# A change to a kernel

A Trainium2 kernel in raw Bass. Each change is traced through the code before it is run; then its result is given, and at the end why.

## The reference

~~~python
import math
import jax, jax.numpy as jnp
from jax import lax
import numpy as np
D_MODEL = 1024
BATCH = 1
SEQ = 256
DEPTH = 2
CHUNK = 64
N_MIXERS = 2
D_FF = 2816
PLE_DIM = 256
S5_GROUP = 16
S5_GROUPS = D_MODEL // S5_GROUP
S5_STATE = 64
SB_HEAD_DIM = 64
SB_HEADS = D_MODEL // SB_HEAD_DIM
Q_BLOCK = 128
N_A = (DEPTH + 1) // 2
N_B = DEPTH // 2
EPS = 1e-6
DT_MIN = 1e-3
DT_MAX = 1e-1
kernel_name = 'hybrid_s5_stickbreaking_macaron'
def rmsnorm(x, g):
    xf = x.astype(jnp.float32)
    y = xf * lax.rsqrt(jnp.mean(xf * xf, axis=-1, keepdims=True) + EPS)
    return (y * g.astype(jnp.float32)).astype(x.dtype)
def swiglu(x, w1, w3, w2):
    return (jax.nn.silu(x @ w1) * (x @ w3)) @ w2
def _cmul(ar, ai, br, bi):
    return ar * br - ai * bi, ar * bi + ai * br
def _s5_combine(e1, e2):
    a1r, a1i, b1r, b1i = e1
    a2r, a2i, b2r, b2i = e2
    ar, ai = _cmul(a2r, a2i, a1r, a1i)
    cr, ci = _cmul(a2r, a2i, b1r, b1i)
    return ar, ai, cr + b2r, ci + b2i
def s5_mixer(h, w_in, a_re, a_im, log_dt, b_re, b_im, c_re, c_im, d_skip, w_glu):
    bsz, seq_len, _ = h.shape
    f32 = jnp.float32
    u = h @ w_in
    ug = u.astype(f32).reshape(bsz, seq_len, S5_GROUPS, S5_GROUP)
    lam_re = jnp.minimum(a_re.astype(f32), -1e-4)
    lam_im = a_im.astype(f32)
    dt = jnp.exp(log_dt.astype(f32))[:, None]
    mag = jnp.exp(lam_re * dt)
    abar_re = mag * jnp.cos(lam_im * dt)
    abar_im = mag * jnp.sin(lam_im * dt)
    den = lam_re * lam_re + lam_im * lam_im
    nr = abar_re - 1.0
    ni = abar_im
    fr = (nr * lam_re + ni * lam_im) / den
    fi = (ni * lam_re - nr * lam_im) / den
    bre = b_re.astype(f32)
    bim = b_im.astype(f32)
    bbar_re = fr[..., None] * bre - fi[..., None] * bim
    bbar_im = fr[..., None] * bim + fi[..., None] * bre
    bu_re = jnp.einsum('blgh,gph->blgp', ug, bbar_re)
    bu_im = jnp.einsum('blgh,gph->blgp', ug, bbar_im)
    a_seq_re = jnp.broadcast_to(abar_re, (1, seq_len, S5_GROUPS, S5_STATE))
    a_seq_im = jnp.broadcast_to(abar_im, (1, seq_len, S5_GROUPS, S5_STATE))
    _, _, s_re, s_im = lax.associative_scan(
        _s5_combine, (a_seq_re, a_seq_im, bu_re, bu_im), axis=1)
    y = (jnp.einsum('blgp,ghp->blgh', s_re, c_re.astype(f32))
         - jnp.einsum('blgp,ghp->blgh', s_im, c_im.astype(f32)))
    y = y.reshape(bsz, seq_len, D_MODEL) + d_skip.astype(f32) * u.astype(f32)
    z = jax.nn.gelu(y).astype(h.dtype)
    z_out, z_gate = jnp.split(z @ w_glu, 2, axis=-1)
    return z_out * jax.nn.sigmoid(z_gate)
def stick_breaking_mixer(h, w_qkv, w_o):
    bsz, seq_len, _ = h.shape
    qkv = (h @ w_qkv).reshape(bsz, seq_len, 3, SB_HEADS, SB_HEAD_DIM)
    q = qkv[:, :, 0].transpose(0, 2, 1, 3)
    k = qkv[:, :, 1].transpose(0, 2, 1, 3)
    v = qkv[:, :, 2].transpose(0, 2, 1, 3)
    scale = SB_HEAD_DIM ** -0.5
    outs = []
    for blk in range(seq_len // Q_BLOCK):
        start = blk * Q_BLOCK
        end = start + Q_BLOCK
        qb = q[:, :, start:end]
        kb = k[:, :, :end]
        vb = v[:, :, :end]
        z = jnp.einsum('bhqd,bhkd->bhqk', qb, kb).astype(jnp.float32) * scale
        t_pos = start + jnp.arange(Q_BLOCK)[:, None]
        s_pos = jnp.arange(end)[None, :]
        strict = s_pos < t_pos
        log_keep = jnp.where(strict, jax.nn.log_sigmoid(-z), 0.0)
        later = lax.cumsum(log_keep, axis=3, reverse=True) - log_keep
        att = jnp.where(strict, jnp.exp(jax.nn.log_sigmoid(z) + later), 0.0)
        outs.append(jnp.einsum('bhqk,bhkd->bhqd', att.astype(vb.dtype), vb))
    o = jnp.concatenate(outs, axis=2).transpose(0, 2, 1, 3).reshape(bsz, seq_len, D_MODEL)
    return o @ w_o
def setup_inputs(seed: int = 0) -> dict:
    key = jax.random.key(seed)
    ks = jax.random.split(key, 32)
    f32 = jnp.float32
    nrm = lambda k, shape, s: jax.random.normal(k, shape, f32) * s
    gain = lambda k, shape: 1.0 + 0.02 * jax.random.normal(k, shape, f32)
    d_in = D_MODEL ** -0.5
    a_im0 = math.pi * jnp.arange(S5_STATE, dtype=f32)
    return {
        'x': jax.random.normal(ks[0], (BATCH, SEQ, D_MODEL), f32),
        'p': jax.random.normal(ks[1], (DEPTH, BATCH, SEQ, PLE_DIM), f32),
        'ffn1_norm': gain(ks[2], (DEPTH, D_MODEL)),
        'ffn1_w1': nrm(ks[3], (DEPTH, D_MODEL, D_FF), d_in),
        'ffn1_w3': nrm(ks[4], (DEPTH, D_MODEL, D_FF), d_in),
        'ffn1_w2': nrm(ks[5], (DEPTH, D_FF, D_MODEL), D_FF ** -0.5),
        'mix_norm': gain(ks[6], (DEPTH, D_MODEL)),
        'ffn2_norm': gain(ks[7], (DEPTH, D_MODEL)),
        'ffn2_w1': nrm(ks[8], (DEPTH, D_MODEL, D_FF), d_in),
        'ffn2_w3': nrm(ks[9], (DEPTH, D_MODEL, D_FF), d_in),
        'ffn2_w2': nrm(ks[10], (DEPTH, D_FF, D_MODEL), D_FF ** -0.5),
        'ple_norm': gain(ks[11], (DEPTH, D_MODEL)),
        'ple_proj': nrm(ks[12], (DEPTH, PLE_DIM, D_MODEL), PLE_DIM ** -0.5),
        'ple_gate': nrm(ks[13], (DEPTH, D_MODEL, D_MODEL), d_in),
        's5_w_in': nrm(ks[14], (N_A, D_MODEL, D_MODEL), d_in),
        's5_a_re': -0.5 + 0.01 * jax.random.normal(ks[15], (N_A, S5_GROUPS, S5_STATE), f32),
        's5_a_im': a_im0 + 0.01 * jax.random.normal(ks[16], (N_A, S5_GROUPS, S5_STATE), f32),
        's5_log_dt': jax.random.uniform(ks[17], (N_A, S5_GROUPS), f32,
                                        math.log(DT_MIN), math.log(DT_MAX)),
        's5_b_re': nrm(ks[18], (N_A, S5_GROUPS, S5_STATE, S5_GROUP), (2 * S5_GROUP) ** -0.5),
        's5_b_im': nrm(ks[19], (N_A, S5_GROUPS, S5_STATE, S5_GROUP), (2 * S5_GROUP) ** -0.5),
        's5_c_re': nrm(ks[20], (N_A, S5_GROUPS, S5_GROUP, S5_STATE), S5_STATE ** -0.5),
        's5_c_im': nrm(ks[21], (N_A, S5_GROUPS, S5_GROUP, S5_STATE), S5_STATE ** -0.5),
        's5_d': jax.random.normal(ks[22], (N_A, D_MODEL), f32),
        's5_w_glu': nrm(ks[23], (N_A, D_MODEL, 2 * D_MODEL), d_in),
        'sb_w_qkv': nrm(ks[24], (N_B, D_MODEL, 3 * D_MODEL), d_in),
        'sb_w_o': nrm(ks[25], (N_B, D_MODEL, D_MODEL), d_in),
        'final_norm': gain(ks[26], (D_MODEL,)),
    }
def reference(x, p, ffn1_norm, ffn1_w1, ffn1_w3, ffn1_w2, mix_norm, ffn2_norm,
              ffn2_w1, ffn2_w3, ffn2_w2, ple_norm, ple_proj, ple_gate,
              s5_w_in, s5_a_re, s5_a_im, s5_log_dt, s5_b_re, s5_b_im,
              s5_c_re, s5_c_im, s5_d, s5_w_glu, sb_w_qkv, sb_w_o, final_norm):
    h = x
    for i in range(DEPTH):
        h = h + 0.5 * swiglu(rmsnorm(h, ffn1_norm[i]), ffn1_w1[i], ffn1_w3[i], ffn1_w2[i])
        hn = rmsnorm(h, mix_norm[i])
        j = i // N_MIXERS
        if i % N_MIXERS == 0:
            m = s5_mixer(hn, s5_w_in[j], s5_a_re[j], s5_a_im[j], s5_log_dt[j],
                         s5_b_re[j], s5_b_im[j], s5_c_re[j], s5_c_im[j],
                         s5_d[j], s5_w_glu[j])
        else:
            m = stick_breaking_mixer(hn, sb_w_qkv[j], sb_w_o[j])
        h = h + m
        h = h + 0.5 * swiglu(rmsnorm(h, ffn2_norm[i]), ffn2_w1[i], ffn2_w3[i], ffn2_w2[i])
        gate = jax.nn.sigmoid(rmsnorm(h, ple_norm[i]) @ ple_gate[i])
        h = h + (p[i].astype(h.dtype) @ ple_proj[i]) * gate
    return rmsnorm(h, final_norm)
_drawn_inputs = setup_inputs
def setup_inputs(seed=0):
    import zlib
    import numpy as np
    out = dict(_drawn_inputs(seed))
    spreads = {}
    factors = {'ffn1_norm': 5.244,
     'mix_norm': 12.838,
     'ffn2_norm': 6.251,
     'ple_norm': 64.0,
     's5_a_re': 64.0,
     's5_b_re': 3.119,
     's5_b_im': 3.188,
     's5_c_re': 3.149,
     's5_c_im': 3.158,
     'final_norm': 7.837}
    for name, (base, spread) in spreads.items():
        noise = np.random.default_rng([zlib.crc32(name.encode()), seed]).standard_normal(out[name].shape)
        drawn = base * np.exp(spread * noise) if base else spread * noise
        out[name] = __import__('jax').numpy.asarray(drawn.astype(out[name].dtype))
    for name, factor in factors.items():
        out[name] = (out[name] * factor).astype(out[name].dtype)
    return out
~~~

## The kernel

This version passes the check below. Parts that the changes do not touch are left out, as marked.

~~~python
from contextlib import ExitStack
import concourse.bass as bass
from concourse import mybir
F32 = mybir.dt.float32
F32R = mybir.dt.float32r
BF16 = mybir.dt.bfloat16
ALU = mybir.AluOpType
ACT = mybir.ActivationFunctionType
P = 128
EPS = 1e-6
HALF = [0, 0, 1, 0, 1, 0, 1, 0, 1, 0]
TURN = 6.28125, 0.0019354820251464844, -1.7484556e-07
# ... lines 13 to 17 left out
        self.n0 = first_chunk
        self.u = operand
        self.f = ffn
        self.e = gates
        self.q = ples
CHUNKS = {"ffn1": 66, "ffn2": 66, "s5": 24, "attn": 32, "ple": 10, "final": 0}
SETS = {"ffn1": 1, "ffn2": 1, "s5": 2, "attn": 2, "ple": 1, "final": 0}
KINDS = [("ffn1", 0), ("s5", 0), ("ffn2", 0), ("ple", 0), ("ffn1", 1), ("attn", 1), ("ffn2", 1), ("ple", 1), ("final", 1)]
FFN_IN_TWO = 68
def plan(kinds):
    stages, n, u, f, e, q = [], 0, 0, 0, 0, 0
    for index, (kind, layer) in enumerate(kinds):
        stages.append(Stage(kind, layer, index, n, u, f, e, q))
        e, q = e + 4 * (kind in ("s5", "ple")), q + (kind == "ple")
        n, u, f = n + CHUNKS[kind], u + SETS[kind], f + (kind[:3] == "ffn")
        if kind[:3] == "ffn" and index:
            n += FFN_IN_TWO - CHUNKS[kind]
    return stages, n
def hybrid_trunk(nc, x, p, ffn1_norm, ffn1_w1, ffn1_w3, ffn1_w2, mix_norm, ffn2_norm, ffn2_w1, ffn2_w3, ffn2_w2,
                 ple_norm, ple_proj, ple_gate, s5_w_in, s5_a_re, s5_a_im, s5_log_dt, s5_b_re, s5_b_im,
                 s5_c_re, s5_c_im, s5_d, s5_w_glu, sb_w_qkv, sb_w_o, final_norm, out, kinds=KINDS):
    _, T, D = x.shape
    DFF = ffn1_w1.shape[2]
    KD = D // P
    TB = T // P
    NG = DFF // 256
    NB = KD // 2
    RING = 3
    stages, n_chunks = plan(kinds)
    NH, DH = 16, 64
    SCALE = DH ** -0.5
    MASKED = -1e30
    H, S = s5_b_re.shape[3], s5_b_re.shape[2]
    NQ = D // (2 * H)
    TAU, NC = 4, T // 4
    QG = 8
    STEPS = NH + 2
    DEPTH = 3
    norms = [ffn1_norm, mix_norm, ffn2_norm, ple_norm]
    norm_of = {"ffn1": 0, "s5": 1, "attn": 1, "ffn2": 2, "ple": 3}
    ffn_weights = {"ffn1": (ffn1_w1, ffn1_w3, ffn1_w2), "ffn2": (ffn2_w1, ffn2_w3, ffn2_w2)}
    with ExitStack() as ctx:
        top = [-(-nc.sbuf_base // 32) * 32]
        spot = {}
        def sb(name, shape, dt=F32, at=None):
            size = 2 if dt == BF16 else 4
            for d in shape[1:]:
                size *= d
            if at is None:
                at = top[0]
                top[0] += -(-size // 32) * 32
            spot[name] = at
            return nc.alloc_sbuf_tensor_at(name, shape, dt, offset=at)
        def sem(name):
            return ctx.enter_context(nc.semaphore(name))
        raw = sb("raw", [P, RING, 1024])
        w_hi = sb("w_hi", [P, RING, 1024], F32R)
        w_lo = sb("w_lo", [P, RING, 1024], F32R)
        xT = sb("xT", [P, KD, T])
        op_both = sb("op_both", [P, 2, KD, 2, T], F32R)
        op_hi, op_lo = op_both[:, :, :, 0, :], op_both[:, :, :, 1, :]
        squares = sb("squares", [P, 2, 2, T])
        square_sum = sb("square_sum", [P, 2, T])
        mean_sq = sb("mean_sq", [P, TB])
        r_col = sb("r_col", [P, TB])
        minus_half = sb("minus_half", [P, TB])
        r_diag = sb("r_diag", [P, TB, P])
        r_row = sb("r_row", [P, T])
        gain_rows = sb("gain_rows", [9 * KD, P])
        gain = sb("gain", [P, 9 * KD])
        a_n = sb("a_n", [P, 2, T])
        b_n = sb("b_n", [P, 2, T])
        silu = sb("silu", [P, 2, T])
        prod = sb("prod", [P, 2, T])
        g_hi = sb("g_hi", [P, 2, 2, T], F32R)
        g_lo = sb("g_lo", [P, 2, 2, T], F32R)
        rows_in = sb("rows_in", [P, TB, D], at=spot["g_hi"])
        p_rows = sb("p_rows", [P, TB, T])
        s5_rows = sb("s5_rows", [NQ, 4, P])
        skip = sb("skip", [P, NQ // 4, 2 * H], at=spot["p_rows"])
        p_hi = sb("p_hi", [P, 2, T], F32R)
# ... lines 99 to 106 stand in the diff
        zeros_b = sb("zeros_b", [P, P], BF16)
        half_1 = spot["op_both"] + 2 * KD * T * 4, spot["op_both"] + 3 * KD * T * 4
        mixer = top[0]
        w_in_state = sb("w_in_state", [P, 2, NQ, TAU, 2, H])
        w_state_out = sb("w_state_out", [P, 2, NQ, TAU + 1, 2, H])
        z_ops = sb("z_ops", [P, 2, NB, 4, T], F32R, at=spot["w_in_state"])
        turn_cos = sb("turn_cos", [P, NQ, NC])
        turn_sin = sb("turn_sin", [P, NQ, NC])
        decay = sb("decay", [P, NQ, NC])
        dense = sb("dense", [P, 2, 2, NQ * H], at=spot["turn_cos"])
        within = [sb(f"within{i}", [P, NQ // 2, P], at=half_1[1 - i]) for i in range(2)]
        x_scaled = sb("x_scaled", [P, KD, T], at=half_1[0])
        u_steps = sb("u_steps", [P, NQ, NC], at=spot["g_hi"])
        b_in = sb("b_in", [P, 2, NQ, H], at=half_1[0])
        c_in = sb("c_in", [P, 2, NQ, H], at=half_1[0] + 2 * NQ * H * 4)
        c_rows = sb("c_rows", [P, KD, 2, S], at=half_1[1])
        tmp = sb("tmp", [P, 2, NQ * 32], at=spot["decay"])
        small = sb("small", [P, 32, NQ], at=spot["p_hi"])
        scratch = sb("scratch", [P, 2, 512], at=spot["p_hi"])
        dt_rows = sb("dt_rows", [NQ, 2])
        g_all = sb("g_all", [P, 2 * NG, 2, T], F32R, at=mixer)
        low_part = sb("low_part", [P, 2, 2, T], at=mixer + 16 * NG * T)
        kT = sb("kT", [P, KD, T], at=mixer)
        qT = sb("qT", [P, KD, T], at=mixer + 4 * KD * T)
        val = sb("val", [P, TB, D], at=mixer + 8 * KD * T)
        HW = T + P
        z_abs, z_exp, z_log, drop, att = (sb(name, [P, DEPTH, HW], at=mixer + 12 * KD * T + 4 * DEPTH * HW * i)
                                           for i, name in enumerate(("z_abs", "z_exp", "z_log", "drop", "att")))
        drop_both = sb("drop_both", [P, DEPTH, 2, HW], F32R, at=mixer + 12 * KD * T + 20 * DEPTH * HW)
# ... lines 136 to 140 left out
        misc = ctx.enter_context(nc.psum_tensor("misc", [P, 512], F32))
# ... lines 142 to 148 left out
        p_landed = sem("p_landed")
        p_turned = sem("p_turned")
        p_hi_done, p_lo_done = sem("p_hi_done"), sem("p_lo_done")
        gate_taken, gate_ready, gated = sem("gate_taken"), sem("gate_ready"), sem("gated")
        masks_made = sem("masks_made")
        s5_landed, rows_spread = sem("s5_landed"), sem("rows_spread")
        s5_turned, small_ready = sem("s5_turned"), sem("small_ready")
        c_landed, b_landed = sem("c_landed"), sem("b_landed")
        c_turned, c_ready = sem("c_turned"), sem("c_ready")
        angles_ready, phasors_ready = sem("angles_ready"), sem("phasors_ready")
        pool_step = sem("pool_step")
        weights_ready = sem("weights_ready")
        dense_ready, halves_placed = sem("dense_ready"), sem("halves_placed")
        state_zeroed, state_first = sem("state_zeroed"), sem("state_first")
        turns_ready = sem("turns_ready")
        block_done, block_skip = sem("block_done"), sem("block_skip")
        block_first, block_taken = sem("block_first"), sem("block_taken")
        turned_done, turned_taken = sem("turned_done"), sem("turned_taken")
        u_scaled, u_placed = sem("u_scaled"), sem("u_placed")
        s_in_done, y_done = sem("s_in_done"), sem("y_done")
        dve_step = sem("dve_step")
        scanned, state_re, state_im = sem("scanned"), sem("state_re"), sem("state_im")
        u_turned, z_turned = sem("u_turned"), sem("z_turned")
        x_back = sem("x_back")
        gelu_done = sem("gelu_done")
        bank_taken = sem("bank_taken")
        z_done, abs_done, exp_done, log_done = sem("z_done"), sem("abs_done"), sem("exp_done"), sem("log_done")
# ... lines 176 to 181 stand in the diff
        x_new = sem("x_new")
        op_hi_done, op_lo_done = sem("op_hi_done"), sem("op_lo_done")
        squared = sem("squared")
        squares_used = sem("squares_used")
        sum_ready = sem("sum_ready")
        sum_col = sem("sum_col")
        mean_ready = sem("mean_ready")
        r_ready = sem("r_ready")
        diag_ready = sem("diag_ready")
        r_spread = sem("r_spread")
        r_row_ready = sem("r_row_ready")
        a_taken, b_taken = sem("a_taken"), sem("b_taken")
        low_copied, a_normed, down_summed = sem("low_copied"), sem("a_normed"), sem("down_summed")
        silu_done, prod_done = sem("silu_done"), sem("prod_done")
        g_hi_done, g_lo_done = sem("g_hi_done"), sem("g_lo_done")
        out_turned = sem("out_turned")
        out_rows = [sem("out_rows0"), sem("out_rows1")]
        stored = sem("stored")
        scaled = sem("scaled")
        def gain_col(st, k):
            i = (8 if st.kind == "final" else 2 * norm_of[st.kind] + st.layer) * KD + k
            return gain[:, i:i + 1]
        def a_chunk(w, half, col):
            return w[half * 512:(half + 1) * 512, col].rearrange("(k p) c -> p k c", p=P)
        def slot_a(buf, n):
            return buf[:, n % RING, :].rearrange("p (k c) -> p k c", k=4)
        GATE, OUT = 0, 1
# ... lines 209 to 252 left out
        z_bank = [misc] + [acc[b].rearrange("p a t -> p (a t)") for b in (0, 1, 3)]
        Z_BANKS = len(z_bank)
# ... lines 255 to 357 left out
        def _(pool):
            pool.memset(ident[:, :], 0.0).then_inc(ident_zeroed, 1)
            pool.memset(ones[:, :], 1.0).then_inc(consts_ready, 1)
            pool.memset(minus_half[:, :], -0.5).then_inc(consts_ready, 1)
            pool.memset(zeros_b[:, :], 0.0).then_inc(consts_ready, 1)
            pool.memset(half_pi[:, :], 1.5707963267948966).then_inc(consts_ready, 1)
            pool.wait_ge(ident_zeroed, 1)
            pool.affine_select(out=ident[:, :], in_=ident[:, :], compare_op=ALU.not_equal, fill=1.0, base=0,
                               pattern=[[-1, P]], channel_multiplier=1).then_inc(consts_ready, 1)
            def norm(v):
                last = 3 if stages[v].kind == "final" else 4
                sq = squares_used
                pool.wait_ge(squared, 4 * v + 2)
                if v:
                    pool.wait_ge(sum_col, v)
                pool.tensor_tensor(square_sum[:, :, :], squares[:, 0], squares[:, 1], ALU.add).then_inc(sq, 2)
                for b in range(2, last):
                    pool.wait_ge(sq, 4 * v + b)
                    pool.wait_ge(squared, 4 * v + b + 1)
                    pool.tensor_tensor(square_sum[:, :, :], square_sum[:, :, :], squares[:, b % 2], ALU.add)\
                        .then_inc(sq, 1)
                pool.wait_ge(sq, 4 * v + last)
                pool.tensor_tensor(square_sum[:, 0], square_sum[:, 0], square_sum[:, 1], ALU.add).then_inc(sum_ready, 1)
                if v == 0 and any(o.kind == "s5" for o in stages):
                    s5_skip()
                    pool.memset(w_state_out[:, 0, NQ // 2:], 0.0).then_inc(state_zeroed, 1)
                pool.wait_ge(mean_ready, v + 1)
                pool.tensor_tensor(r_col[:, :], mean_sq[:, :], minus_half[:, :], ALU.pow).then_inc(r_ready, 1)
# ... lines 386 to 399 stand in the diff
                    pool.wait_ge(drop_done, h + 1)
                    for c in (0, T):
                        d = drop[:, h % DEPTH, c:c + P]
                        pool.affine_select(out=d, in_=d, compare_op=ALU.is_gt, fill=0.0, base=0,
                                           pattern=[[1, P]], channel_multiplier=-1).then_inc(drop_masked, 1)
            links = [0]
            def link(ins):
                links[0] += 1
                ins.then_inc(pool_step, 1)
                pool.wait_ge(pool_step, links[0])
            def tt(o, a, b, op=ALU.mult):
                link(pool.tensor_tensor(o, a, b, op))
            def ts(o, a, m, b):
                link(pool.tensor_scalar(o, a, m, b, ALU.mult, ALU.add))
            def sm(i):
                return small[:, i, :]
            def s5_skip():
                pool.wait_ge(small_ready, 3)
                for quad in range(4):
                    r = slice(32 * quad, 32 * quad + 32)
                    link(pool.tensor_tensor(skip[r], ident[r, r].unsqueeze(1).broadcast_to([32, KD, 32]),
                                            small[r, 3, 0:KD].unsqueeze(2).broadcast_to([32, KD, 32]), ALU.mult))
            def s5_parameters():
                lam_re, lam_im, dt, skip_col, decay_log, angle, mag, cos, sin, fr, fi, t0, t1, t2 = range(14)
                A, F, E = 14, 22, 0
                pool.wait_ge(angles_ready, 2)
                pool.wait_ge(phasors_ready, 3)
                pool.wait_ge(b_landed, 16 * 2)
                pool.wait_ge(c_ready, 2)
                def product(o_re, o_im, a_re, a_im, b_re, b_im, x, y):
                    tt(x, a_re, b_re)
                    tt(y, a_im, b_im)
                    tt(o_re, x, y, ALU.subtract)
                    tt(x, a_re, b_im)
                    tt(y, a_im, b_re)
                    tt(o_im, x, y, ALU.add)
# ... lines 436 to 439 left out
                def alike(x, n):
                    return x.unsqueeze(1).broadcast_to([P, n, NQ])
                tt(a_re[1], sm(mag), sm(cos))
                tt(a_im[1], sm(mag), sm(sin))
                link(pool.tensor_scalar(sm(decay_log), a_re[1], -1.0, None, ALU.add))
                tt(sm(t0), sm(decay_log), sm(lam_re))
                tt(sm(t1), a_im[1], sm(lam_im))
                tt(sm(fr), sm(t0), sm(t1), ALU.add)
# ... lines 448 to 457 left out
                def over(x, n):
                    return x.unsqueeze(2).broadcast_to([P, NQ, n])
# ... lines 460 to 470 left out
                for tau in range(TAU):
                    dense_table(tau, f_re[TAU - 1 - tau], f_im[TAU - 1 - tau], b_in, (ALU.subtract, ALU.add))
                pool.wait_ge(state_zeroed, 4)
                for j in range(1, TAU + 1):
                    if j == TAU:
                        pool.memset(within[0][:, :, :], 0.0).then_inc(weights_ready, 1)
                    dense_table(TAU + j - 1, a_re[j], a_im[j], c_in, (ALU.add, ALU.subtract))
# ... lines 478 to 508 left out
        def _(act):
# ... lines 510 to 532 left out
            def ffn(st, nxt):
                n0, base = st.n0, NG * st.f
                def do_silu(g):
                    act.wait_ge(a_taken, base + g + 1)
                    if st.f or not isinstance(g, int) or g:
                        act.wait_ge(prod_done, base + g)
                    act.activation(silu[:, :, :], a_n[:, :, :], ACT.Silu).then_inc(silu_done, 1)
                def do_g_hi(g, half):
                    act.wait_ge(prod_done, base + g + 1)
# ... lines 542 to 596 left out
            def ffn_in_two(st, nxt):
                n0, base = st.n0, NG * st.f
# ... lines 599 to 601 left out
                for g in range(NG):
# ... lines 603 to 617 left out
                    act.wait_ge(prod_done, base + g + 1)
# ... lines 619 to 648 left out
            def s5_in():
                act.wait_ge(s5_landed, 16 * 4)
                act.activation(s5_rows[:, 2, :].rearrange("q (e p) -> q e p", e=2),
                               dt_rows[:, :].unsqueeze(2).broadcast_to([NQ, 2, S]), ACT.Copy).then_inc(rows_spread, 1)
# ... lines 653 to 665 left out
            def zero_state(i):
                half = w_state_out[:, 1, 16 * i:16 * i + 16].rearrange("p q t e h -> p (q t e h)")
                act.activation(half.rearrange("p (n c) -> p n c", c=P), zeros_b[:, :].unsqueeze(1).broadcast_to([P, 20, P]),
# ... lines 669 to 742 left out
            def attention(st, nxt):
# ... lines 744 to 757 left out
                def rounded_drop(h):
                    act.wait_ge(drop_masked, 2 * h + 2)
                    if h >= DEPTH:
                        act.wait_ge(exponent_done, h - DEPTH + 1)
                    act.activation(drop_both[:, h % DEPTH, 0], drop[:, h % DEPTH], ACT.Copy).then_inc(drop_hi_done, 1)
                def weights_of(h):
                    act.wait_ge(exponent_done, h + 1)
                    if h >= DEPTH:
                        act.wait_ge(o_done, h - DEPTH + 1)
                    act.activation(att[:, h % DEPTH], z_bank[h % Z_BANKS][:, 0:HW], ACT.Exp).then_inc(att_done, 1)
                def softplus_part(h):
                    act.wait_ge(z_done, h + 1)
                    act.activation(z_abs[:, h % DEPTH], z_bank[h % Z_BANKS][:, 0:HW], ACT.Abs).then_inc(abs_done, 1)
                    act.wait_ge(abs_done, h + 1)
                    act.activation(z_exp[:, h % DEPTH], z_abs[:, h % DEPTH], ACT.Exp, scale=-1.0).then_inc(exp_done, 1)
                    act.wait_ge(exp_done, h + 1)
                    if h >= DEPTH:
                        act.wait_ge(drop_done, h - DEPTH + 1)
                    act.activation(z_log[:, h % DEPTH], z_exp[:, h % DEPTH], ACT.Ln, bias=1.0).then_inc(log_done, 1)
                for s in range(STEPS):
                    if s % 2 == 0:
# ... lines 779 to 782 left out
                        if s < NH:
                            softplus_part(s)
                    else:
                        if s > 1:
                            weights_of(s - 2)
                        if s < NH:
# ... lines 789 to 825 left out
        def _(dve):
# ... lines 827 to 842 left out
            def stat_mean(v):
                dve.wait_ge(sum_col, v + 1)
                dve.tensor_scalar(mean_sq[:, :], stat[:, 0:TB], 1.0 / D, EPS, ALU.mult, ALU.add).then_inc(mean_ready, 1)
# ... lines 846 to 853 left out
            def residual_from_acc(v, u, f, n):
                dve.wait_ge(x_new, 4 * v)
                for b in range(NB):
                    dve.wait_ge(acc_done, NB * f + b + 1)
                    dve.scalar_tensor_tensor(out=xT[:, 2 * b:2 * b + 2, :], in0=acc[b][:, :, :], scalar=0.5,
                                             in1=xT[:, 2 * b:2 * b + 2, :], op0=ALU.mult, op1=ALU.add)\
# ... lines 860 to 878 left out
            def s5_angles():
# ... lines 880 to 883 left out
                link(dve.tensor_scalar(t0, angle, 1.0 / (2 * 3.141592653589793), ROUND, ALU.mult, ALU.add), wait=False)
                link(dve.tensor_tensor(decay_log, lam_re, dt, ALU.mult))
                link(dve.tensor_scalar(t0, t0, -ROUND, None, ALU.add))
                for part in TURN:
                    link(dve.scalar_tensor_tensor(out=angle, in0=t0, scalar=-part, in1=angle, op0=ALU.mult, op1=ALU.add))
# ... lines 889 to 891 left out
                link(dve.tensor_tensor(t1, t1, t2, ALU.add))
                dve.reciprocal(t2, t1).then_inc(angles_ready, 1)
            r_bc = r_row[:, :].unsqueeze(1).broadcast_to([P, 2, T])
            def ffn(st, nxt):
                n0, base, v = st.n0, NG * st.f, st.v
                def take_a(n, g):
                    dve.wait_ge(pe_done, n + 1)
                    if st.f or not isinstance(g, int) or g:
                        dve.wait_ge(silu_done, base + g)
                    dve.tensor_tensor(a_n[:, :, :], bank[0][:, :, :], r_bc, ALU.mult).then_inc(a_taken, 1)
                def take_b(n, g):
                    dve.wait_ge(pe_done, n + 1)
                    dve.tensor_tensor(b_n[:, :, :], bank[1][:, :, :], r_bc, ALU.mult).then_inc(b_taken, 1)
                    dve.wait_ge(silu_done, base + g + 1)
                    dve.wait_ge(b_taken, base + g + 1)
                    if st.f or not isinstance(g, int) or g:
                        dve.wait_ge(g_hi_done, base + g)
                    dve.tensor_tensor(prod[:, :, :], silu[:, :, :], b_n[:, :, :], ALU.mult).then_inc(prod_done, 1)
                def do_g_lo(g, half):
                    dve.wait_ge(g_hi_done, base + g + 1)
# ... lines 912 to 960 left out
            def ffn_in_two(st, nxt):
                n0, base, v = st.n0, NG * st.f, st.v
                normed, summed = NG * (st.f - 1), NB * (st.f - 1)
                copied = (2 * NG + NB) * (st.f - 1)
                def sum_a(g):
                    dve.wait_ge(pe_done, n0 + 4 * g + 2)
                    dve.wait_ge(low_copied, copied + 2 * g + 1)
                    dve.wait_ge(silu_done, base + g)
                    dve.tensor_tensor(a_n[:, :, :], pairs[0][:, :, 0, :], low_part[:, 0], ALU.add).then_inc(a_taken, 1)
                def norm_a(g):
                    dve.wait_ge(a_taken, base + g + 1)
                    dve.tensor_tensor(a_n[:, :, :], a_n[:, :, :], r_bc, ALU.mult).then_inc(a_normed, 1)
                def take_b(g):
                    dve.wait_ge(pe_done, n0 + 4 * g + 4)
                    dve.wait_ge(low_copied, copied + 2 * g + 2)
                    dve.tensor_tensor(b_n[:, :, :], pairs[1][:, :, 0, :], low_part[:, 1], ALU.add).then_inc(b_taken, 1)
                    dve.wait_ge(silu_done, base + g + 1)
                    dve.wait_ge(b_taken, base + g + 1)
                    dve.wait_ge(g_hi_done, base + g)
                    dve.tensor_tensor(prod[:, :, :], silu[:, :, :], b_n[:, :, :], ALU.mult).then_inc(prod_done, 1)
                def low_g(g):
                    dve.wait_ge(g_hi_done, base + g + 1)
                    dve.tensor_tensor(g_all[:, 2 * g:2 * g + 2, 1, :], prod[:, :, :], g_all[:, 2 * g:2 * g + 2, 0, :].bitcast(F32),
                                      ALU.subtract).then_inc(g_lo_done, 1)
                def residual(j):
# ... lines 986 to 988 left out
                    dve.tensor_tensor(b_n[:, :, :], y[:, :, 0, :], low_part[:, j % 2], ALU.add).then_inc(down_summed, 1)
# ... lines 990 to 994 left out
                    dve.tensor_tensor(xj, xj, b_n[:, :, :], ALU.add).then_inc(x_new, 1)
# ... lines 996 to 1030 left out
            def ple(st, nxt):
# ... lines 1032 to 1040 left out
                for j in range(NB):
# ... lines 1042 to 1052 left out
                    dve.tensor_tensor(xj, xj, b_n[:, :, :], ALU.add).then_inc(x_new, 1)
# ... lines 1054 to 1063 left out
            def s5_blocks(c):
# ... lines 1065 to 1072 left out
                if c == 0:
                    dve.wait_ge(block_done, b + 1)
                    dve.tensor_tensor(kk[:, :, 0:32], kk[:, :, 0:32], skip[:, 4 * b:4 * b + 4, :], ALU.add)\
# ... lines 1076 to 1079 left out
            def s5(st, nxt):
# ... lines 1081 to 1101 left out
                def turn_back(g):
# ... lines 1103 to 1113 left out
                    link(dve.tensor_tensor(A, A, B, ALU.add), wait=False)
                    dve.tensor_tensor(C, C, E, ALU.subtract).then_inc(x_back, 1)
                def scan(g):
                    cos, sin, fall = tables(g)
                    dve.wait_ge(dve_step, links[0])
                    dve.tensor_tensor_scan(B, fall, A, 0.0, ALU.mult, ALU.add).then_inc(scanned, 1)
                    dve.wait_ge(x_back, g + 1)
                    dve.tensor_tensor_scan(E, fall, C, 0.0, ALU.mult, ALU.add).then_inc(scanned, 1)
# ... lines 1122 to 1130 left out
                    dve.tensor_tensor(s_im, A, C, ALU.add).then_inc(state_im, 1)
                for i in range(24):
# ... lines 1133 to 1137 left out
                    if i >= 8:
                        which, j, half = GLU[i - 8]
                        if half and which == OUT:
# ... lines 1141 to 1149 left out
                            dve.tensor_tensor(xj, xj, b_n[:, :, :], ALU.add).then_inc(x_new, 1)
                split(n0 + 26)
                op_low(v, u, NB - 1)
            def attention(st, nxt):
# ... lines 1154 to 1160 left out
                    else:
                        op = dve.tensor_tensor(dst, bank[0][:, :, :], r_bc, ALU.mult)
                    op.then_inc(bank_taken, 2)
                def take_out(j):
                    xj = xT[:, 2 * j:2 * j + 2, :]
                    dve.wait_ge(x_new, 4 * nxt.v)
                    dve.tensor_tensor(xj, xj, out_bank[j][:, :, :], ALU.add).then_inc(x_new, 1)
                split(n0 + 3)
                split(n0 + 4)
                stat_mean(st.v)
                stat_diag(st.v)
                split(n0 + 5)
                stat_row(st.v)
                for n in range(n0 + 6, n0 + 12):
                    split(n)
                dve.wait_ge(r_row_ready, st.v + 1)
                dve.wait_ge(bank_taken, 8)
                take_kq(0, 0)
                split(n0 + 12)
                split(n0 + 13)
                take_kq(0, 1)
                def low_drop(h):
                    dve.wait_ge(drop_hi_done, h + 1)
                    dve.tensor_tensor(drop_both[:, h % DEPTH, 1], drop[:, h % DEPTH],
                                      drop_both[:, h % DEPTH, 0].bitcast(F32), ALU.subtract).then_inc(drop_lo_done, 1)
                def drop_of(h):
                    dve.wait_ge(log_done, h + 1)
                    if h >= DEPTH:
# ... lines 1189 to 1194 stand in the diff
                            take_kq((s - 1) // 4 + 1, (s - 1) // 2 % 2)
                        if s:
                            low_drop(s - 1)
# ... lines 1198 to 1208 stand in the diff
                            dve.tensor_tensor(op_lo[:, HALF[o_set], j, :], o_bank, op_hi[:, HALF[o_set], j, :].bitcast(F32),
                                              ALU.subtract).then_inc(op_lo_done, 1)
                for j in range(NB):
                    dve.wait_ge(pe_done, n0 + 29 + j)
                    take_out(j)
                    split(n0 + 31 + j)
                    op_low(nxt.v, nxt.u, j)
            for b in range(NB):
                dve.wait_ge(x_turned, b + 1)
                dve.tensor_copy(xT[:, 2 * b:2 * b + 2, :], acc[b][:, :, :]).then_inc(x_new, 1)
            split(0)
            dve.wait_ge(gain_ready, 1)
            op_low(0, 0, 0)
            op_low(0, 0, 1)
            split(1)
            op_low(0, 0, 2)
            op_low(0, 0, 3)
            for st, nxt in zip(stages, stages[1:] + [None]):
                if st.kind[:3] == "ffn":
                    (ffn_in_two if st.v else ffn)(st, nxt)
                if st.kind == "s5":
                    s5(st, nxt)
                if st.kind == "ple":
                    ple(st, nxt)
                if st.kind == "attn":
                    attention(st, nxt)
                if st.kind == "final":
# ... lines 1236 to 1243 left out
        def _(pe):
# ... lines 1245 to 1408 left out
                    for kind, *which in BETWEEN.get((i, k), []):
                        work[kind](*which)
                def at(i):
                    h = 4 * (i % 2) if i < 8 else 4 * GLU[i - 8][2]
                    hooks = {h + k: lambda k=k: between(i, k) for k in range(4)}
                    if i == 1:
                        hooks = {h + 3: lambda: stat_sum(st.v)}
                    if i == 2:
                        hooks = {h + 1: lambda: stat_spread(st.v)}
                    return hooks
                for i in range(24):
                    n = n0 + i
                    if i < 8:
                        if i >= 4 and i % 2 == 0:
                            pe.wait_ge(u_placed, i // 2 - 1)
                        chunk_a(n, n % RING, i % 2, bank[i // 2 % 2], u, ready=i >= 2,
                                hooks=at(i))
                    else:
                        which, j, half = GLU[i - 8]
                        if which == GATE and j < 2 and half == 0:
                            pe.wait_ge(u_placed, 3 + j)
                        if (which, j) in ((OUT, 1), (GATE, 2)) and half == 0:
                            pe.wait_ge(x_back, 4)
                        pe.wait_ge(op_lo_done, KD * (u + 1) + 4 * (half + 1))
                        o = glu_bank[which][j]
                        if j == NB - 1:
                            o = o.rearrange("p (k t) -> p k t", k=2)
                        chunk_a(n, n % RING, half, o, u + 1, hooks=at(i))
# ... lines 1437 to 1450 stand in the diff
                    pe.wait_ge(op_lo_done, KD * o_set[0] + j)
                for first in (True, False):
                    for h in (2 * j, 2 * j + 1):
                        oh = o_bank[DH * (h % 2):DH * (h % 2) + DH, :]
                        if first:
                            pe.matmul(oh, val[:, 0, h * DH:(h + 1) * DH], att[:, h % DEPTH, 0:T], start=True, stop=True,
                                      skip_group_check=True)
                        else:
                            mm = pe.matmul(oh[:, P:T], val[:, 1, h * DH:(h + 1) * DH], att[:, h % DEPTH, T:HW], start=False,
                                           stop=True, skip_group_check=True)
                mm.then_inc(o_done, 2)
            def scores(j):
                pe.wait_ge(bank_taken, 8 + 4 * (j // 2 + 1))
                if 2 * j >= Z_BANKS:
                    pe.wait_ge(att_done, 2 * j + 2 - Z_BANKS)
                for first in (True, False):
                    for h in (2 * j, 2 * j + 1):
                        zb, rows = z_bank[h % Z_BANKS], slice(DH * (h % 2), DH * (h % 2) + DH)
                        if first:
                            pe.matmul(zb[:, 0:T], kT[rows, j, 0:P], qT[rows, j, :], start=True, stop=True,
                                      skip_group_check=True)
                        else:
                            mm = pe.matmul(zb[:, T:HW], kT[rows, j, P:T], qT[rows, j, P:T], start=False, stop=True,
                                           skip_group_check=True)
                mm.then_inc(z_done, 2)
            def middle(s):
                if s % 2 == 0:
                    scores(s // 2)
                elif s >= 3:
                    weighted_sums((s - 3) // 2)
            o_set = [0]
            def attention(st):
# ... lines 1483 to 1511 left out
                for s in range(STEPS):
# ... lines 1513 to 1520 left out
                    elif s == 15:
                        pe.wait_ge(att_done, 13)
# ... lines 1523 to 1530 left out
                    if 0 < s <= NH:
# ... lines 1532 to 1540 left out
            def ffn_in_two(st, nxt):
                n0, base, v, u = st.n0, NG * st.f, st.v, st.u
# ... lines 1543 to 1557 left out
                for g in range(NG):
                    n = n0 + 4 * g
                    if g:
                        pe.wait_ge(a_taken, base + g)
# ... lines 1562 to 1572 left out
                    else:
                        pe.wait_ge(b_taken, base + g)
                        for half in range(2):
                            up(n + 2 + half, 1, half)
                for j in range(NB):
                    h = j % 2
                    if j < 2:
                        pe.wait_ge((a_taken, b_taken)[h], base + NG)
                    else:
                        pe.wait_ge(down_summed, 2 * (NB * (st.f - 1) + j - 2) + 1)
                    for c in range(6):
# ... lines 1584 to 1586 left out
                        for kk in kks:
                            f = 4 * c + kk
                            if j == 0 and f % 2 == 0:
                                pe.wait_ge(g_lo_done, base + f // 2 + 1)
# ... lines 1591 to 1603 left out
            def ffn(st, nxt):
                n0, base, v, u = st.n0, NG * st.f, st.v, st.u
# ... lines 1606 to 1638 left out
                if st.f:
                    pe.wait_ge(b_taken, base)
# ... lines 1641 to 1648 left out
                def whole(g):
                    n, s = g * 6 + (n0 - 2), n0 + 4
                    pe.wait_ge(a_taken, g + base)
                    up(n, s, 0)
                    pe.wait_ge(b_taken, g + base)
                    up(n + 2, s + 2, 1)
                    pe.wait_ge(g_lo_done, g + base)
                    down(n + 4, s + 4, 0)
                with pe.Fori(1, NG - peeled(nxt)) as g:
                    whole(g)
                for g in range(NG - peeled(nxt), NG):
                    whole(g)
                n = n0 + 6 * (NG - 1) - 2
                pe.wait_ge(g_lo_done, base + NG)
                pe.wait_ge(lo_done, n + 8)
                for m in range(KD):
                    for j in range(2):
                        mm = down_tile(n + 6, m, j, 1)
                    if m % 2:
                        mm.then_inc(acc_done, 1)
                pe.matmul(bank[0][:, 0, 0:2], zeros_b[:, :], zeros_b[:, 0:2], start=True, stop=True).then_inc(pe_done, 2)
            pe.wait_ge(consts_ready, 5)
            pe.wait_ge(rows_landed, 16 * TB)
            for k in range(KD):
                for tb in range(TB):
                    mm = pe.transpose(acc[k // 2][:, k % 2, tb * P:(tb + 1) * P], rows_in[:, tb, k * P:(k + 1) * P],
                                      ident[:, :])
                if k % 2:
                    mm.then_inc(x_turned, 1)
# ... lines 1678 to 1684 stand in the diff
                if st.kind == "s5":
                    s5(st)
                if st.kind == "ple":
                    ple(st)
                if st.kind == "attn":
                    attention(st)
                if st.kind == "final":
                    for j in range(NB):
                        if j == NB - 1:
                            last_sum(st.v)
                        pe.wait_ge(scaled, 2 * j + 2)
                        pe.wait_ge(gate_taken, 4 * st.q - 2 + min(j, 2))
                        for tb in range(TB):
                            for k in range(2):
                                mm = pe.transpose(acc[j][:, tb, k * P:(k + 1) * P], x_scaled[:, 2 * j + k, tb * P:(tb + 1) * P],
                                                  ident[:, :])
                        mm.then_inc(out_turned, 1)
_INS = ['x', 'p', 'ffn1_norm', 'ffn1_w1', 'ffn1_w3', 'ffn1_w2', 'mix_norm', 'ffn2_norm', 'ffn2_w1', 'ffn2_w3',
        'ffn2_w2', 'ple_norm', 'ple_proj', 'ple_gate', 's5_w_in', 's5_a_re', 's5_a_im', 's5_log_dt', 's5_b_re',
        's5_b_im', 's5_c_re', 's5_c_im', 's5_d', 's5_w_glu', 'sb_w_qkv', 'sb_w_o', 'final_norm']
_OUTS = [((1, 256, 1024), 'float32')]
def kernel(**inputs):
    import numpy as _np
    import concourse.bacc as _bacc
    from concourse import mybir as _mybir
    from concourse.bass_utils import run_bass_kernel_spmd as _run
    nc = _bacc.Bacc("TRN2", target_bir_lowering=False, num_devices=1)
    arrays, args = {}, []
# ... lines 1713 to 1723 left out
~~~

## The check

Each version is built for the chip and then run in the instruction-level simulator with its race detector on. The run must end, and the outputs must be finite and agree with the reference within bounds. A version can fail by a data race, a semaphore race, a deadlock, NaN or inf, wrong values, a read of memory that it has not written, or a refusal by the build. The simulator fills memory that was never written with NaN and refuses most reads of bytes that still belong to an earlier tile. The race detector takes semaphore waits and drains, with what follows from them, as order. Queue order serves between TensorE's matmuls and transposes, except in the row-tile case below; on another engine it does not order a compute instruction's write after an earlier compute instruction's read, whatever the distance. It also counts as data races, when nothing orders them, two engines on one PSUM bank and 32-partition quadrant, reads included; two matmuls from different row tiles of one tiling mode into one bank and quadrant; and two Pool instructions in which different Q7 cores both read or both write the same 16 partitions, the cores being counted from each operand's start partition. A wait on an engine's compute instruction covers its earlier compute instructions. Most reads of SBUF or PSUM bytes last written under another tensor's name are refused, padding included.

## Change 1, to the kernel above

~~~diff
--- before.py
+++ after.py
@@ -99,8 +99,7 @@
         p_lo = sb("p_lo", [P, 2, T], F32R)
         minus_tri = sb("minus_tri", [P, P], F32R)
         minus_ones = sb("minus_ones", [P, P], F32R)
-        ident_b = sb("ident_b", [P, P], BF16)
-        masked_b = sb("masked_b", [P, P], BF16)
+        later_keys = sb("later_keys", [P, P])
         ident = sb("ident", [P, P])
         ones = sb("ones", [P, P])
         half_pi = sb("half_pi", [P, 1])
@@ -176,6 +175,7 @@
         drop_done, drop_masked = sem("drop_done"), sem("drop_masked")
         drop_hi_done, drop_lo_done = sem("drop_hi_done"), sem("drop_lo_done")
         exponent_done, att_done, o_done = sem("exponent_done"), sem("att_done"), sem("o_done")
+        z_masked = sem("z_masked")
         gain_turned = sem("gain_turned")
         gain_ready = sem("gain_ready")
         acc_done = sem("acc_done")
@@ -386,14 +386,11 @@
             pool.wait_ge(consts_ready, 5)
             pool.memset(minus_tri[:, :].bitcast(F32), -1.0).then_inc(masks_made, 1)
             pool.memset(minus_ones[:, :].bitcast(F32), -1.0).then_inc(masks_made, 1)
-            pool.memset(ident_b[:, :], 0.0).then_inc(masks_made, 1)
-            pool.memset(masked_b[:, :], 0.0).then_inc(masks_made, 1)
-            pool.wait_ge(masks_made, 4)
+            pool.memset(later_keys[:, :], 0.0).then_inc(masks_made, 1)
+            pool.wait_ge(masks_made, 3)
             pool.affine_select(out=minus_tri[:, :], in_=minus_tri[:, :].bitcast(F32), compare_op=ALU.is_ge, fill=0.0, base=0,
                                pattern=[[-1, P]], channel_multiplier=1).then_inc(masks_made, 1)
-            pool.affine_select(out=ident_b[:, :], in_=ident_b[:, :], compare_op=ALU.not_equal, fill=1.0, base=0,
-                               pattern=[[-1, P]], channel_multiplier=1).then_inc(masks_made, 1)
-            pool.affine_select(out=masked_b[:, :], in_=masked_b[:, :], compare_op=ALU.is_gt, fill=MASKED, base=0,
+            pool.affine_select(out=later_keys[:, :], in_=later_keys[:, :], compare_op=ALU.is_gt, fill=MASKED, base=0,
                                pattern=[[1, P]], channel_multiplier=-1).then_inc(masks_made, 1)
             def attention():
                 for h in range(NH):
@@ -1189,6 +1186,12 @@
                         dve.wait_ge(exponent_done, h - DEPTH + 1)
                     dve.scalar_tensor_tensor(out=drop[:, h % DEPTH], in0=z_bank[h % Z_BANKS][:, 0:HW], scalar=0.0,
                                              in1=z_log[:, h % DEPTH], op0=ALU.max, op1=ALU.add).then_inc(drop_done, 1)
+                def mask_later_keys(h):
+                    dve.wait_ge(masks_made, 5)
+                    dve.wait_ge(drop_done, h + 1)
+                    zz = z_bank[h % Z_BANKS][:, 0:HW].rearrange("p (c x) -> p c x", x=P)[:, 0:3:2, :]
+                    dve.tensor_tensor(zz, zz, later_keys[:, :].unsqueeze(1).broadcast_to([P, 2, P]), ALU.add)\
+                        .then_inc(z_masked, 1)
                 for s in range(STEPS):
                     if s % 2 == 0:
                         if 2 <= s <= 12:
@@ -1198,11 +1201,13 @@
                         split(n0 + 14 + s)
                         if s < NH:
                             drop_of(s)
+                            mask_later_keys(s)
                     else:
                         if s < NH:
                             drop_of(s)
                             low_drop(s - 1)
                             split(n0 + 14 + s)
+                            mask_later_keys(s)
                         if s >= 3:
                             j = (s - 3) // 2
                             dve.wait_ge(op_hi_done, KD * o_set + j + 1)
@@ -1437,14 +1442,14 @@
             def exponent(h):
                 zb = z_bank[h % Z_BANKS]
                 pe.wait_ge(drop_lo_done, h + 1)
+                pe.wait_ge(z_masked, h + 1)
                 def add(o, a, b):
                     return pe.matmul(o, a, b, start=False, stop=True, skip_group_check=True)
                 for i in range(2):
                     d = drop_both[:, h % DEPTH, i]
                     add(zb[:, 0:HW], minus_tri[:, :], d)
-                    add(zb[:, P:T], minus_ones[:, :], d[:, T:HW])
-                add(zb[:, 0:P], ident_b[:, :], masked_b[:, :])
-                add(zb[:, T:HW], ident_b[:, :], masked_b[:, :]).then_inc(exponent_done, 1)
+                    mm = add(zb[:, P:T], minus_ones[:, :], d[:, T:HW])
+                mm.then_inc(exponent_done, 1)
             def weighted_sums(j):
                 pe.wait_ge(att_done, 2 * j + 2)
                 if j:
@@ -1678,7 +1683,7 @@
             pe.wait_ge(gains_landed, 16 * 5)
             R = 9 * KD
             pe.transpose(misc[:, 0:R], gain_rows[0:R, :], ident[0:R, 0:R]).then_inc(gain_turned, 1)
-            pe.wait_ge(masks_made, 7)
+            pe.wait_ge(masks_made, 5)
             for st, nxt in zip(stages, stages[1:] + [None]):
                 if st.kind[:3] == "ffn":
                     (ffn_in_two if st.v else ffn)(st, nxt)
~~~

### Trace

1. The hunks in order.
   - Allocation: `ident_b` and `masked_b` (BF16 `[P, P]`) go, and `later_keys` (F32 `[P, P]`) comes.
   - One new semaphore, `z_masked`.
   - Pool set-up: three memsets in place of four, wait 4→3, and two `affine_select`s in place of three, so `masks_made` totals 5.
   - DVE `mask_later_keys(h)`: in-place add on columns 0:128 and 256:384 of `z_bank[h % 4]`, reading `later_keys`.
   - DVE step loop: the call is placed after `drop_of(s)` on even steps and after `split` on odd steps.
   - PE `exponent(h)`: a new wait on `z_masked`, two BF16 matmuls removed, and `exponent_done` moved to the last F32R matmul.
   - PE start: `masks_made` wait 7→5.

2. Space and addresses. The two BF16 tiles took 128·2 = 256 bytes each per partition, 512 together, and both are multiples of 32. `later_keys` takes 128·4 = 512. Everything after it, `ident`, `zeros_b` and `mixer` included, keeps its offset. The aliases computed from `spot` do not move. `ident_b` and `masked_b` appear in no remaining printed line; the left-out lines cannot be checked. The printed semaphore names number roughly a hundred, below the 256 on the core, of which some are reserved.

3. The `masks_made` count. The memsets of `minus_tri`, `minus_ones` and `later_keys` give 3. `pool.wait_ge(masks_made, 3)` can be met only by those three, because both selects come after it in the Pool queue. The selects add 2, total 5. `pe.wait_ge(masks_made, 5)` and `dve.wait_ge(masks_made, 5)` need all five increments, so either completion order of the selects gives the same meaning. Both selects start at partition 0, and each core handles its own 16 partitions. No old value of 7 remains in the printed lines.

4. Contents of the mask. `later_keys` is zeroed and waited for, then kept where `x - p > 0` and filled with -1e30 elsewhere. In `scores`, the stationary operand is `kT`, so partition is key and column is query. A strict mask keeps query > key, which is `x > p`. The removed product was `ident_b.T @ masked_b = masked_b`, the same matrix apart from bf16 rounding of 1e30. The same pattern also masks `drop` on Pool.

5. Shape of the view. HW = 256 + 128 = 384. `rearrange("p (c x) -> p c x", x=P)` gives c = 3, and `[0:3:2]` takes c = 0 and 2, which are columns 0:128 and 256:384. The removed matmuls wrote `zb[:, 0:P]` and `zb[:, T:HW]`, the same columns. `later_keys[:, :].unsqueeze(1).broadcast_to([P, 2, P])` is `[128, 2, 128]`, matching `zz`. For bank 0, `misc[:, 0:HW]` is an access pattern before the rearrange; for the others the base is already a flattened `acc[b]`.

6. Legality on DVE. The inputs are one PSUM tensor and one SBUF tensor. The PSUM page of the Trainium skill limits VectorE to one PSUM tensor input and wants 4-byte dtypes for writes; both hold. All operands start at partition 0. Input and output are the identical pattern, so no partially overlapping halves arise.

7. Does PSUM accumulation survive the vector write? For each head, `scores` runs `zb[:, 0:T]` with `start=True`, clearing the bank's bits and setting columns 0:256. It then runs `zb[:, T:HW]` with `start=False` onto clear bits, overwriting and setting 256:384. DVE changes the data but not the bits, by the PSUM page. The `exponent` matmuls use `start=False` over 0:HW and P:T, where every bit is set, so they add onto the masked z. The same page warns that a non-zero seed is unsafe when bits are clear; here the PE set them just before, in this same bank, with no intervening `first_mm` there. That warning is met.

8. Does anything read z after the mask and want it unmasked? ACT's Abs reads it in `softplus_part(h)`. `exp_done` follows `abs_done`, `log_done` follows `exp_done`, and `drop_of(h)` waits `log_done >= h + 1`. DVE's own read is in `drop_of(h)`, whose completion is awaited by `dve.wait_ge(drop_done, h + 1)` before the write. Queue order is therefore not relied on for the write after that read. `weights_of(h)` reads after `exponent_done`, when the masked value is wanted.

9. Bank conflicts, by hand.
   - h = 0 (misc): z_done reaches 2, Abs, Exp, Ln, `drop_done` = 1, mask, `z_masked` = 1. PE `exponent(0)` waits `drop_lo_done >= 1` and `z_masked >= 1`.
   - h = 1 (acc[0]): DVE does `drop_of(1)`, `low_drop(0)`, `split`, `mask(1)`. PE may be in `exponent(0)` on misc, a different bank.
   - h = 6 (acc[1]): `scores(3)` waited `att_done >= 4`, then z_done reaches 8; the mask on 6 follows. The next writer of that bank, `scores(5)`, waits `att_done >= 8`, covering head 6 and, behind it, `exponent_done` 7 and `z_masked` 7. Head 7 lies in acc[3].
   - h = 15 (acc[3]): the mask precedes `exponent(15)` and hence `weights_of(15)`.
   A pair's `z_done` rises by 2 only at its last matmul. Since the Trainium skill's TensorE page has MATMULs complete in program order, both banks of the pair are written before the mask starts.

10. Is the new PE wait a deadlock risk? On an even step DVE runs `low_drop(s-1)`, `split`, `drop_of(s)`, `mask(s)`. On an odd step it runs `drop_of(s)`, `low_drop(s-1)`, `split`, `mask(s)`. `low_drop(h)` comes in step h + 1, after `mask(h)` in either parity. So when `drop_lo_done` is h + 1, the mask of h has already been issued, and its own waits are `drop_done`, from DVE itself, and `masks_made`, from set-up. For h = 15, `mask(15)` is in step 15 and `low_drop(15)` in step 16. PE's set-up already needs `masks_made` 5 before any stage. No cycle forms.

11. Is `z_masked` ever ambiguous? Only DVE increments it, once per head. Mask h + 1 could complete before mask h only if unordered; `dve.wait_ge(drop_done, h + 2)` precedes mask h + 1, and `drop_of(h + 1)` was issued after mask h (on an odd step `drop_of(s)` also comes after `mask(s-1)`). A wait on an engine's compute instruction covers its earlier compute instructions, so the count is ordered.

12. The moved `exponent_done`. `mm` is bound on each trip of `for i in range(2)` and leaves with i = 1, the final `zb[:, P:T]` matmul. Completion is in program order, so all four adds are covered. `drop_both` reuse behind `exponent_done` still sees all its readers finished.

13. Numbers. A masked entry becomes z - 1e30 = -1e30 in fp32, and the drop sums leave it there. Exp gives 0, and nothing overflows. Unmasked entries add 0 and keep z exactly. Drop uses unmasked z, by step 8.

14. Weighing. No fault was met. The riskiest access is the DVE write into a live accumulation bank. `dve.wait_ge(drop_done, h + 1)` closes it on the read side, `pe.wait_ge(z_masked, h + 1)` on the matmul side, and the `has_written` bits set by `scores` make the later adds accumulate. What remains open is only left-out lines that might still name the removed tiles or the old count. The forecast is a pass.

Verdict before the run: it passes the check (chance of passing: 91 in 100).

### Result

The version passed the check. It also gave the right result on a Trainium2 chip.

## Why change 1 passed

A near version produced NaN or inf:

~~~text
NonfiniteError: dt.float32@misc_set:[[512, 128], [1, 384]]_acted has 4832 nonfinite elements, 9.830729166666668%
~~~

From that version to this one (the hunks that bear on the fault; 3 others are left out):

~~~diff
--- before.py
+++ after.py
@@ -47,4 +47,5 @@
     NH, DH = 16, 64
     SCALE = DH ** -0.5
+    MASKED = -1e30
     H, S = s5_b_re.shape[3], s5_b_re.shape[2]
     NQ = D // (2 * H)
@@ -385,20 +387,17 @@
             pool.memset(minus_tri[:, :].bitcast(F32), -1.0).then_inc(masks_made, 1)
             pool.memset(minus_ones[:, :].bitcast(F32), -1.0).then_inc(masks_made, 1)
-            pool.wait_ge(masks_made, 2)
+            pool.memset(later_keys[:, :], 0.0).then_inc(masks_made, 1)
+            pool.wait_ge(masks_made, 3)
             pool.affine_select(out=minus_tri[:, :], in_=minus_tri[:, :].bitcast(F32), compare_op=ALU.is_ge, fill=0.0, base=0,
                                pattern=[[-1, P]], channel_multiplier=1).then_inc(masks_made, 1)
+            pool.affine_select(out=later_keys[:, :], in_=later_keys[:, :], compare_op=ALU.is_gt, fill=MASKED, base=0,
+                               pattern=[[1, P]], channel_multiplier=-1).then_inc(masks_made, 1)
             def attention():
-                def later_keys_out(tile, h, done):
+                for h in range(NH):
+                    pool.wait_ge(drop_done, h + 1)
                     for c in (0, T):
-                        d = tile[:, h % DEPTH, c:c + P]
+                        d = drop[:, h % DEPTH, c:c + P]
                         pool.affine_select(out=d, in_=d, compare_op=ALU.is_gt, fill=0.0, base=0,
-                                           pattern=[[1, P]], channel_multiplier=-1).then_inc(done, 1)
-                for s in range(STEPS):
-                    if s >= 2:
-                        pool.wait_ge(att_done, s - 1)
-                        later_keys_out(att, s - 2, att_masked)
-                    if s < NH:
-                        pool.wait_ge(drop_done, s + 1)
-                        later_keys_out(drop, s, drop_masked)
+                                           pattern=[[1, P]], channel_multiplier=-1).then_inc(drop_masked, 1)
             links = [0]
             def link(ins):
@@ -1188,4 +1187,10 @@
                     dve.scalar_tensor_tensor(out=drop[:, h % DEPTH], in0=z_bank[h % Z_BANKS][:, 0:HW], scalar=0.0,
                                              in1=z_log[:, h % DEPTH], op0=ALU.max, op1=ALU.add).then_inc(drop_done, 1)
+                def mask_later_keys(h):
+                    dve.wait_ge(masks_made, 5)
+                    dve.wait_ge(drop_done, h + 1)
+                    zz = z_bank[h % Z_BANKS][:, 0:HW].rearrange("p (c x) -> p c x", x=P)[:, 0:3:2, :]
+                    dve.tensor_tensor(zz, zz, later_keys[:, :].unsqueeze(1).broadcast_to([P, 2, P]), ALU.add)\
+                        .then_inc(z_masked, 1)
                 for s in range(STEPS):
                     if s % 2 == 0:
@@ -1197,4 +1202,5 @@
                         if s < NH:
                             drop_of(s)
+                            mask_later_keys(s)
                     else:
                         if s < NH:
@@ -1202,4 +1208,5 @@
                             low_drop(s - 1)
                             split(n0 + 14 + s)
+                            mask_later_keys(s)
                         if s >= 3:
                             j = (s - 3) // 2
@@ -1436,4 +1443,5 @@
                 zb = z_bank[h % Z_BANKS]
                 pe.wait_ge(drop_lo_done, h + 1)
+                pe.wait_ge(z_masked, h + 1)
                 def add(o, a, b):
                     return pe.matmul(o, a, b, start=False, stop=True, skip_group_check=True)
@@ -1444,5 +1452,5 @@
                 mm.then_inc(exponent_done, 1)
             def weighted_sums(j):
-                pe.wait_ge(att_masked, 2 * (2 * j + 2))
+                pe.wait_ge(att_done, 2 * j + 2)
                 if j:
                     pe.wait_ge(op_lo_done, KD * o_set[0] + j)
~~~

The easiest place to break is the range of the `ACT.Exp` input. On a key not earlier than the query, `drop` is zeroed there and for every later key, so the bare exponent is z itself, with nothing bounding it. On an allowed key the key's own drop, `max(z, 0)` plus the log term, is subtracted, so the exponent is at most about 0.

This version makes `dve.tensor_tensor(zz, zz, later_keys...)` add -1e30 in PSUM first. `pe.wait_ge(z_masked, h + 1)`, then `exponent_done`, put that before Exp, which returns 0. The rule comes from the code: mask before Exp. The `has_written` rule, from the PSUM page, lets the later adds accumulate onto the vector-written data, because `scores` has just set those bits.

The near version has no such add: it clears `att` with Pool's `later_keys_out(att, s - 2, att_masked)` after Exp. Its message counts 4832 nonfinite of 128·384 = 49152, which is 9.83%. The name `misc` with `acted` and the width 384 make `weights_of` on the misc bank the likely place: Exp overflowed on later keys before Pool could replace them. The message does not name the instruction. That the large z comes from the `mix_norm` factor 12.838 is likely, not run separately.

The trace in hindsight. The forecast was right. Steps 7 to 9 and 13 decide it: bits set by `scores`, ordered readers of z, bank reuse behind `att_done`, and "Exp gives 0, and nothing overflows". Recounted: head 6 is in acc[1], `scores(5)` waits for 8, the `masks_made` total is 5, and there are four adds before `exponent_done`. 

Step 13 is thin: it does not say that z alone could overflow Exp, nor that the key's own drop bounds allowed entries. That is the very risk the near version ran into. Step 2's semaphore total rested on left-out lines; the pass settles that, as well as the doubt about left-out users of the removed tiles or the old count.

To carry over. When a mask moves around an exponential, bound the exponential's input on the masked entries as well as its masked result. When a vector write masks a live PSUM bank, check that the preceding matmuls set its bits and that the later adds wait for it.
